# A change to a kernel

A Trainium2 kernel in raw Bass. Each change is traced through the code before it is run; then its result is given, and at the end why.

## The inputs

From the reference program:

~~~python
D_MODEL = 1024
BATCH = 1
SEQ = 128
DEPTH = 1
DEC_BATCH = 1
DEC_SEQ = 1024
PAST_LEN = 128
GRID_W = 64
POOL_GROUPS = 4
POOL_GROUP_DIM = D_MODEL // 8
POOL_DIM = POOL_GROUPS * POOL_GROUP_DIM
POOL_WINDOWS = (2, 4, 8, 16)
DN_HEADS = 8
DN_HEAD_DIM = D_MODEL // DN_HEADS
DN_DIM = DN_HEADS * DN_HEAD_DIM
CONV_K = 5
CHUNK = 64
N_BRANCH = 2
N_EXPERTS = 16
EXPERT_DIM = D_MODEL
EC_FACTOR = 2
EPS = 1e-6
OFF_POOL = 0
OFF_Q = OFF_POOL + POOL_DIM
OFF_K = OFF_Q + DN_DIM
OFF_V = OFF_K + DN_DIM
OFF_G = OFF_V + DN_DIM
OFF_BETA = OFF_G + DN_DIM
OFF_ALPHA = OFF_BETA + 2 * DN_HEADS
OFF_MERGE = OFF_ALPHA + 2 * DN_HEADS
IN_COLS = OFF_MERGE + N_BRANCH * D_MODEL
kernel_name = "hybrid_pool_deltanet_ec_diffusion_step"
_drawn_inputs = setup_inputs
def setup_inputs(seed: int = 0) -> dict:
    key = jax.random.key(seed)
    ks = jax.random.split(key, 26)
    f32 = jnp.float32
    def nrm(k, shape, scale):
        return jax.random.normal(k, shape, f32) * scale
    st_shape = (DEC_BATCH, DEPTH, DN_HEADS, DN_HEAD_DIM, DN_HEAD_DIM)
    a_log = jnp.log(jax.random.uniform(ks[10], (DEPTH, 2, DN_HEADS), f32, 1.0, 16.0))
    dt = jax.random.uniform(ks[11], (DEPTH, 2, DN_HEADS), f32, 1e-3, 1e-1)
    dt_bias = dt + jnp.log(-jnp.expm1(-dt))
    return {
        "x_prompt": nrm(ks[0], (BATCH, SEQ, D_MODEL), 1.0),
        "x_sample": nrm(ks[1], (DEC_BATCH, DEC_SEQ, D_MODEL), 1.0),
        "state_dn_fwd": nrm(ks[2], st_shape, 0.5),
        "state_dn_bwd": nrm(ks[3], st_shape, 0.5),
        "c": nrm(ks[4], (DEC_BATCH, D_MODEL), 1.0),
        "c_ctx": nrm(ks[5], (D_MODEL,), 1.0),
        "ada_w": nrm(ks[6], (DEPTH, D_MODEL, 6 * D_MODEL), 0.02),
        "ada_b": nrm(ks[7], (DEPTH, 6 * D_MODEL), 0.02),
        "norm1_g": 1.0 + nrm(ks[8], (DEPTH, D_MODEL), 0.05),
        "norm2_g": 1.0 + nrm(ks[9], (DEPTH, D_MODEL), 0.05),
        "w_in": nrm(ks[12], (DEPTH, D_MODEL, IN_COLS), D_MODEL ** -0.5),
        "pool_w": nrm(ks[13], (DEPTH, POOL_GROUPS, POOL_GROUP_DIM, POOL_GROUP_DIM), POOL_GROUP_DIM ** -0.5),
        "pool_scale": 1.0 + nrm(ks[14], (DEPTH, POOL_DIM), 0.1),
        "pool_proj": nrm(ks[15], (DEPTH, POOL_DIM, D_MODEL), POOL_DIM ** -0.5),
        "dn_conv": nrm(ks[16], (DEPTH, CONV_K, 3 * DN_DIM), CONV_K ** -0.5),
        "dn_a_log": a_log,
        "dn_dt_bias": dt_bias,
        "dn_onorm_g": 1.0 + nrm(ks[17], (DEPTH, DN_HEAD_DIM), 0.05),
        "dn_proj": nrm(ks[18], (DEPTH, DN_DIM, D_MODEL), DN_DIM ** -0.5),
        "w_out": nrm(ks[19], (DEPTH, D_MODEL, D_MODEL), D_MODEL ** -0.5),
        "router_w": nrm(ks[20], (DEPTH, D_MODEL, N_EXPERTS), D_MODEL ** -0.5),
        "exp_w_gate": nrm(ks[21], (DEPTH, N_EXPERTS, D_MODEL, EXPERT_DIM), D_MODEL ** -0.5),
        "exp_w_up": nrm(ks[22], (DEPTH, N_EXPERTS, D_MODEL, EXPERT_DIM), D_MODEL ** -0.5),
        "exp_w_down": nrm(ks[23], (DEPTH, N_EXPERTS, EXPERT_DIM, D_MODEL), EXPERT_DIM ** -0.5),
        "final_norm_g": 1.0 + nrm(ks[24], (D_MODEL,), 0.05),
    }
def setup_inputs(seed=0):
    import zlib
    import numpy as np
    out = dict(_drawn_inputs(seed))
    spreads = {}
    factors = {'state_dn_fwd': 6.441,
     'state_dn_bwd': 5.19,
     'norm2_g': 3.198,
     'pool_scale': 2.74,
     'dn_onorm_g': 7.294}
    for name, (base, spread) in spreads.items():
        noise = np.random.default_rng([zlib.crc32(name.encode()), seed]).standard_normal(out[name].shape)
        drawn = base * np.exp(spread * noise) if base else spread * noise
        out[name] = jnp.asarray(drawn.astype(out[name].dtype))
    for name, factor in factors.items():
        out[name] = (out[name] * factor).astype(out[name].dtype)
    return out
~~~

## The kernel

This version passes the check below. Parts that the changes do not touch are left out, as marked.

~~~python
from contextlib import ExitStack
import numpy as np
import concourse.bass as bass
from concourse import mybir
ALU = mybir.AluOpType
ACT = mybir.ActivationFunctionType
F32 = mybir.dt.float32
F16 = mybir.dt.float16
U32 = mybir.dt.uint32
AX_X = mybir.AxisListType.X
P = 128
D = 1024
KD = D // P
CTX, LAT = 128, 1024
T = CTX + LAT
NT = T // P
H = 8
# ... lines 18 to 23 left out
E = 16
CAP_L, CAP_C = 2 * LAT // E, 2 * CTX // E
CAP = CAP_L + CAP_C
NQ = 4
QD = D // NQ
QROWS = NQ * CAP_C
EPS = 1e-6
OFF_POOL = 0
# ... lines 32 to 37 left out
OFF_MERGE = OFF_ALPHA + 2 * H
# ... lines 39 to 41 left out
SIDE_LOOP = 2 * (H - 1)
PW = CTX + LAT + 4 * PAD
CW = PW - 2 * PAD
LAT0 = CTX + 2 * PAD
LN_EXP = "natural_log_exp_and_others"
ROW_ADA_B, ROW_NORM1, ROW_PSCALE, ROW_ONORM, ROW_CCTX, ROW_C = 0, 48, 56, 60, 61, 69
# ... lines 48 to 57 stand in the diff
def build(nc, a, out_p, out_s, out_sf, out_sb, dbg=None, stop=99):
    ctx = ExitStack()
    with ctx:
        sems = {}
        def sem(name):
            if name not in sems:
                sems[name] = ctx.enter_context(nc.semaphore(name))
            return sems[name]
        def reach(step):
            return sem(next(f"{e}_once" for e, steps in ONCE.items() if step in steps)), 1
        def at_step(step):
            e = next(e for e, steps in ONCE.items() if step in steps)
            return sem(f"{e}_once"), ONCE[e].index(step) + 1
        dve_steps = [0]
        WORDS = (nc.sbuf_usable_end - nc.sbuf_base) // 4 - 64
        arena = ctx.enter_context(nc.sbuf_tensor("arena", [P, WORDS], F32))
        banks = [ctx.enter_context(nc.psum_tensor(f"bank{i}", [P, 512], F32)) for i in range(8)]
        at_word = [0]
        def take(n):
            o = at_word[0]
            at_word[0] += n
            assert at_word[0] <= WORDS, (at_word[0], WORDS)
            return arena[:, o:o + n]
        mod_dram = nc.dram_tensor("mod_dram", (2, 6 * D), F32).ap()
        b_dram = nc.dram_tensor("b_dram", (H * P, T), F32).ap()
        g_dram = nc.dram_tensor("g_dram", (2 * H, T), F32).ap()
        h2_dram = nc.dram_tensor("h2_dram", (T, D), F32).ap()
        x2_dram = nc.dram_tensor("x2_dram", (T, D), F32).ap()
        side_dram = nc.dram_tensor("side_dram", (SIDE * P, T), F32).ap()
        ident, ones, tri_f, tri_b = (take(P) for _ in range(4))
# ... lines 88 to 99 left out
        PERSIST = at_word[0]
        hT = take(KD * T)
        hT3 = hT.rearrange("p (k t) -> p k t", k=KD)
        BT_AT = at_word[0]
# ... lines 104 to 106 left out
        at_word[0] = BT_AT
        x_all = take(NT * D).rearrange("p (t d) -> p t d", t=NT)
        at_word[0] = HEADS_AT
        ada_slot = [take(KD * D).rearrange("p (k n) -> p k n", k=KD) for _ in range(2)]
        rows_in = take(P)
# ... lines 112 to 176 left out
        def modulate_x(act):
            act.wait_ge(*at_step("modT_ready"))
            for j, (c, k, half_) in enumerate(H_USES):
                act.wait_ge(sem("xT_filled"), j + 1)
                n, at = (CTX, 0) if c == 0 else (512, CTX + 512 * half_)
# ... lines 182 to 205 left out
            nc.tensor.transpose(banks[0][:, 128:128 + CONV_ROWS], convr_in[0:CONV_ROWS, :], ident[0:CONV_ROWS, 0:CONV_ROWS]).then_inc(*reach("cols_T"))
# ... lines 207 to 210 left out
            nc.tensor.transpose(banks[0][:, 256:288], mod_r1[0:32, :], ident[0:32, 0:32]).then_inc(*reach("mod1_T"))
# ... lines 212 to 235 left out
            nc.tensor.transpose(banks[0][:, 0:2 * KD], mod_r2[0:2 * KD, :], ident[0:2 * KD, 0:2 * KD]).then_inc(*reach("mod2_T"))
# ... lines 237 to 259 left out
        def dve1(dve):
            n = dve_steps
            def step(ins):
                n[0] += 1
                ins.then_inc(sem("dve_step"), 1)
                dve.wait_ge(sem("dve_step"), n[0])
# ... lines 266 to 323 left out
        at_word[0] = BT_AT
# ... lines 325 to 329 left out
        half = lambda: v3(take(T // 2).bitcast(F16))
        grow = [take(T) for _ in range(2)]
# ... lines 332 to 341 left out
        S = [[take(P) for _ in range(2)] for _ in range(2)]
# ... lines 343 to 346 left out
        HEADS_END = at_word[0]
        at_word[0] = BT_AT + ATTN_AT
        bT3 = take(KD * T).rearrange("p (k t) -> p k t", k=KD)
        at_word[0] = BT_AT
# ... lines 351 to 380 left out
        SPAN = ((0, CTX), (CTX, 512), (CTX + 512, 512))
# ... lines 382 to 395 left out
        def project(pe, h, order, name, k):
            span = int(name[1])
            at, n = SPAN[span]
            place = order.index(name) + 1 if order is FIRST else unit_at(h, name)
            if k == 0:
                if span == 0:
                    if name[0] in MAT:
                        pe.wait_ge(sem(f"w_in{MAT[name[0]]}"), 16 if order is FIRST else 16 * (h + 2))
                    else:
                        x = "ABCDEF".index(name[0])
                        pe.wait_ge(sem(f"w_side_in{x % 2}"), 16 * (h + 1 + x // 2))
                if not (order is FIRST and place <= 2):
                    pe.wait_ge(sem("pj_drained"), place - 2)
            w = w_head[MAT[name[0]]] if name[0] in MAT else w_side["ABCDEF".index(name[0]) % 2]
            ins = nc.tensor.matmul(unit_bank(order, name)[:, 0:n], w[:, k, :], hT3[:, k, at:at + n], start=(k == 0), stop=(k == KD - 1))
            if k == KD - 1:
                ins.then_inc(sem("pj_filled"), 1)
# ... lines 413 to 419 left out
        def evac_unit(act, h, order, name, place=None):
            span = int(name[1])
            at, n = SPAN[span]
# ... lines 423 to 430 left out
            else:
# ... lines 432 to 434 left out
                dst = side[x % 2][:, at:at + n]
            nc.scalar.activation(dst, bank[:, 0:n], ACT.Copy).then_inc(sem("pj_drained"), 1)
        def load_side(sp, tile):
            col = OFF_MERGE + tile * P if not (isinstance(tile, int) and tile >= 2 * KD) else OFF_POOL + (tile - 2 * KD) * P
            par = tile % 2 if isinstance(tile, int) else None
            sp.dma_start(w_side[par], a["w_in"][0].rearrange("(k p) n -> p k n", p=P)[:, :, col:col + P]).then_inc(sem(f"w_side_in{par}"), 16)
        def load_side_loop(sp, h, x):
            sp.dma_start(w_side[x], a["w_in"][0].rearrange("(k p) n -> p k n", p=P)[:, :, bass.ds(OFF_MERGE + (2 * h + x) * P, P)]).then_inc(sem(f"w_side_in{x}"), 16)
        def store_side(sp, h, name, tile, x):
            sp.wait_ge(sem("pj_drained"), unit_at(h, name))
            rows = side_dram[tile * P:(tile + 1) * P, :] if isinstance(tile, int) else side_dram[bass.ds(tile * P, P), :]
            sp.dma_start(rows, side[x]).then_inc(sem(f"side_out{x}"), 16)
        def load_w(sp, h, j):
            off = (OFF_Q, OFF_K, OFF_V, OFF_G)[j]
# ... lines 449 to 456 stand in the diff
                sp.dma_start((out_sf, out_sb)[d].rearrange("b l h k v -> (b l h k) v")[bass.ds(h * P, P), :], S[d][0]).then_inc(sem(f"S_out{d}"), 16)
        def store_b(sp, h):
            sp.wait_ge(sem("b_ready"), h + 1)
            sp.dma_start(b_dram[bass.ds(h * P, P), :], kq_flat[1]).then_inc(sem("b_out"), 16)
        def sync4(sp):
# ... lines 462 to 502 left out
        def body_pe(pe, h, last_h=False):
# ... lines 504 to 521 left out
            for d, name in enumerate(("kk", "kq")):
                if d == 1:
                    pe.wait_ge(sem("q_normed"), h + 1)
                for g in range(3):
                    drained(pe, h, d, name, g)
                    for i in range(3):
                        at = tcol(3 * g + i)
# ... lines 529 to 579 left out
            scan_fills = [(t, i) for t in range(NT) for i in range(3)]
            scan_fills = [scan_fills[j * len(scan_fills) // n_fills] for j in range(n_fills)]
            for t in range(NT):
                for d in range(2):
                    s, ti = S[d][min(t, 1)], tile_at(d, t)
# ... lines 585 to 591 stand in the diff
                    pe.wait_ge(sem(f"R_ready{d}"), h * NT + t + 1)
                    nc.tensor.matmul(TRI[d][1][:, 0:P], Yf[d][:, tile_at(d, t), :], scan[:, 0, d, :], start=True, stop=True).then_inc(sem(f"vn_filled{d}"), 1)
                fill(scan_fills.count((t, 1)))
                for d in range(2):
                    s, ti = S[d][min(t, 1)], tile_at(d, t)
# ... lines 597 to 600 left out
                    nc.tensor.matmul(TRI[d][2][:, 0:P], grow[d][:, ti * P:(ti + 1) * P], s, start=True, stop=False)
# ... lines 602 to 605 left out
            for g in range(3):
                for i in range(3):
                    last = nc.tensor.transpose(TRI[0][g][:, i * P:(i + 1) * P], kq[0][:, 3 * g + i, :], ident)
# ... lines 609 to 611 left out
        def body_act(act, h, last_h=False):
# ... lines 613 to 615 left out
            def silu(j):
# ... lines 617 to 626 left out
                else:
# ... lines 628 to 630 left out
                    nc.scalar.activation(dm_flat[j][:, CTX:T], qkvg[j][:, LAT0:LAT0 + LAT], ACT.Square).then_inc(sem("sq_ready"), 1)
# ... lines 632 to 641 left out
            for d in range(2):
                for b, (at, n) in enumerate(SPAN):
                    filled(act, h, d, ("nq", "nk")[d], b)
                    nc.scalar.activation(dm_flat[d][:, at:at + n], TRI[d][b][:, 0:n], ACT.Ln, bias=eps_c).then_inc(sem(f"drained{d}_act"), 1)
# ... lines 646 to 677 left out
            for lv, b in enumerate(LEVELS):
# ... lines 679 to 681 left out
                done = (("B2",), ("C0",), ("C1",), (), ("C2",), ()) if last_h else (("A2",), (), ("v1",), ("v2",), (), ("B1",))
# ... lines 683 to 702 left out
            nc.scalar.activation(orow, orow, ACT.Exp, scale=-0.5).then_inc(sem("o_rstd"), 1)
        def conv_tap(dve, h, j, tap):
# ... lines 705 to 708 left out
            w = conv_w[:, bass.ds(tap * 3 * H + j * H + h, 1)]
            if tap == 0:
                ins = nc.vector.tensor_scalar(qkvg[j][:, 0:CW], raw[j][:, 0:CW], w, None, ALU.mult)
            else:
                ins = nc.vector.scalar_tensor_tensor(qkvg[j][:, 0:CW], raw[j][:, tap:tap + CW], w, qkvg[j][:, 0:CW], ALU.mult, ALU.add)
            ins.then_inc(sem("tap_done" if tap < TAPS - 1 else "conv_done"), 1)
        def body_dve(dve, h, last_h=False):
            for tap in range(TAPS):
                conv_tap(dve, h, 1, tap)
            for d, name in ((1, "k_normed"), (0, "q_normed")):
                dve.wait_ge(sem("rnorm"), 2 * h + 2 - d)
                nc.vector.tensor_tensor(qkvg[d][:, 0:CTX], qkvg[d][:, 0:CTX], dm_flat[d][:, 0:CTX], ALU.mult)
                nc.vector.tensor_tensor(qkvg[d][:, LAT0:LAT0 + LAT], qkvg[d][:, LAT0:LAT0 + LAT], dm_flat[d][:, CTX:T], ALU.mult).then_inc(sem(name), 1)
            for g in range(3):
# ... lines 723 to 729 stand in the diff
                                                   tab["gc"][:, t, bass.ds(h + d * H, 1)], 0.0, ALU.subtract, ALU.min)
                last.then_inc(sem("gdiff"), 1)
            for d in range(2):
                dve.wait_ge(sem("decay_masked"), 2 * h + d + 1)
                all_drained(dve, h, 0, "kk")
                for g in range(3):
                    nc.vector.tensor_tensor(Yf[d][:, 3 * g:3 * g + 3, :], kq[0][:, 3 * g:3 * g + 3, :], dm[d][:, 3 * g:3 * g + 3, :], ALU.mult).then_inc(sem("lt_ready"), 1)
            for d in range(2):
                nc.vector.tensor_copy(Xs[d], ident_h.unsqueeze(1).to_broadcast([P, NT, P])).then_inc(sem("X_eye"), 1)
            for d in range(2):
                for g in range(3):
                    filled(dve, h, d, "LT", g)
                    nc.vector.tensor_tensor(Yf[d][:, 3 * g:3 * g + 3, :], TRI[d][g][:, 0:384].rearrange("p (t c) -> p t c", t=3),
                                            tab["nbeta"][:, 3 * g:3 * g + 3, bass.ds(h + d * H, 1)].to_broadcast([P, 3, P]), ALU.mult).then_inc(sem(f"drained{d}_dve"), 1)
            for d in range(2):
                dve.wait_ge(sem("grow_exp"), 2 * h + d + 1)
                nc.vector.tensor_tensor(grow[d][:, 0:CTX], qT[:, 0:CTX], grow[d][:, 0:CTX], ALU.mult)
                nc.vector.tensor_tensor(grow[d][:, CTX:T], qT[:, LAT0:LAT0 + LAT], grow[d][:, CTX:T], ALU.mult).then_inc(sem("qd_ready"), 1)
            dve.wait_ge(sem("X_eye"), 2 * h + 2)
            for d in range(2):
                for g in range(3):
                    dve.wait_ge(sem("nL_ready"), 6 * h + 3 * d + g + 1)
                    alone(dve)
                    nc.vector.copy_predicated(Xs[d][:, 3 * g:3 * g + 3, :], masks[:, d, 0, :].unsqueeze(1).to_broadcast([P, 3, P]), nL[d][:, 3 * g:3 * g + 3, :]).then_inc(sem("X_init"), 1)
# ... lines 754 to 766 left out
            for d in range(2):
                for g in range(3):
                    filled(dve, h, d, "fix", g)
                    nc.vector.tensor_tensor(flat(Yf[d], g), TRI[d][g][:, 0:384], flat(Ys[d], g), ALU.add).then_inc(sem(f"drained{d}_dve"), 1)
            for d in range(2):
                dve.wait_ge(sem("vb_ready"), 2 * h + d + 1)
            for t in range(NT):
                for d in range(2):
                    ti = tile_at(d, t)
                    dve.wait_ge(sem(f"kS_filled{d}"), h * NT + t + 1)
                    nc.vector.scalar_tensor_tensor(scan[:, 0, d, :], TRI[d][0][:, 0:P], tab["nbeg"][:, ti, bass.ds(h + d * H, 1)],
                                                   vb[d][:, ti, :], ALU.mult, ALU.add).then_inc(sem(f"R_ready{d}"), 1)
                if not last_h:
                    conv_tap(dve, h + 1, 2 * (t // TAPS), t % TAPS)
                for d in range(2):
# ... lines 782 to 784 left out
                    nc.vector.scalar_tensor_tensor(s, s, tab["dl"][:, ti, bass.ds(h + d * H, 1)], TRI[d][0][:, 0:P], ALU.mult, ALU.add).then_inc(sem(f"S_upd{d}"), 1)
# ... lines 786 to 794 left out
            for g in range(3):
# ... lines 796 to 799 left out
                else:
                    at = tcol(3 * g)
# ... lines 802 to 859 left out
        def _(sp):
# ... lines 861 to 866 left out
        def _(pe):
# ... lines 868 to 876 left out
        def _(act):
# ... lines 878 to 885 left out
        def _(dve):
# ... lines 887 to 898 left out
        def _(pool):
# ... lines 900 to 903 left out
def later(nc, a, v, out_p, out_s, dbg, stop):
    dve_steps = v["dve_steps"]
    alone, reach, at_step = v["alone"], v["reach"], v["at_step"]
    sem, take, at_word, banks, arena = v["sem"], v["take"], v["at_word"], v["banks"], v["arena"]
    ident, cols, modT3, small, eps_c = v["ident"], v["cols"], v["modT3"], v["small"], v["eps_c"]
    hT3 = v["hT3"]
    bT3, w_dn = v["bT3"], v["w_dn"]
    HEADS_END, BT_AT, PERSIST = v["HEADS_END"], v["BT_AT"], v["PERSIST"]
    mod_dram, h2_dram, x2_dram, side_dram = v["mod_dram"], v["h2_dram"], v["x2_dram"], v["side_dram"]
    COLS = ((0, CTX), (CTX, 512), (CTX + 512, 512))
    OPEN_AT = BT_AT + 2 * KD * 512
    BT_FROM = BT_AT + v["ATTN_AT"]
    BACK_AT = BT_FROM + KD * T
    at_word[0] = PERSIST
    mixT = take(KD * T)
    mixT3 = mixT.rearrange("p (k t) -> p k t", k=KD)
    assert at_word[0] <= BT_AT
    at_word[0] = OPEN_AT
# ... lines 922 to 930 left out
    at_word[0] = OPEN_AT
    w_outs = take(KD * D).rearrange("p (k n) -> p k n", k=KD)
    assert at_word[0] <= BT_FROM
    NL = 4
    at_word[0] = BACK_AT
# ... lines 936 to 939 left out
    router = take(KD * E).rearrange("p (k e) -> p k e", k=KD)
    assert BACK_AT + 4 * T <= HEADS_END - 2 * T - 2 * KD * P - 4 * P
    at_word[0] = BT_AT
    w_pp = take(NG * D).rearrange("p (g n) -> p g n", g=NG)
    NTC = 3
    CH = T // NTC
# ... lines 946 to 983 left out
    def pe5(pe):
        pe.wait_ge(sem("b_ready"), H)
        pe.wait_ge(sem("b_in"), 16)
        for n in range(MIX_UNITS):
            dt, c = n // NTC, n % NTC
            half, col = dt // 4, (dt % 4) * P
# ... lines 990 to 1032 left out
        for b, (at, n) in enumerate(COLS):
# ... lines 1034 to 1044 left out
    def dve5(dve):
        n = dve_steps
        def step(ins):
            n[0] += 1
            ins.then_inc(sem("dve_step"), 1)
            dve.wait_ge(sem("dve_step"), n[0])
# ... lines 1051 to 1081 left out
        def means(g):
# ... lines 1083 to 1097 left out
            nc.vector.tensor_tensor(mean, mean, u, ALU.subtract).then_inc(sem("pool_in_ready"), 1)
# ... lines 1099 to 1105 left out
        nc.vector.memset(ctxbuf[0], 0.0).then_inc(*reach("halo_zero"))
# ... lines 1107 to 1115 left out
    def dve6(dve):
        def mix_a(n):
# ... lines 1118 to 1122 left out
            nc.vector.tensor_tensor(g_, g_, banks[n % RING][:, 0:CH], ALU.mult).then_inc(sem("mix_prod"), 1)
        def mix_sum(n):
            dt, c = (n - MIX_UNITS) // NTC, n % NTC
            dve.wait_ge(sem("mix_prod"), n - MIX_UNITS + 1)
            at = dt * T + c * CH
            nc.vector.tensor_tensor(mixT[:, at:at + CH], mixT[:, at:at + CH], sg[dt % NL][:, c * CH:(c + 1) * CH], ALU.add).then_inc(sem("mix_drained"), 1)
        for n in range(MIX_UNITS, 2 * MIX_UNITS):
            mix_a(n)
# ... lines 1131 to 1136 stand in the diff
    XR = 2
    x_t = [take(D) for _ in range(XR)]
    assert at_word[0] <= BACK_AT
    at_word[0] = BACK_AT
    h2_t = [take(D) for _ in range(XR)]
    prod = [take(D) for _ in range(XR)]
    h2T = [take(D).rearrange("p (k t) -> p k t", k=KD) for _ in range(XR)]
    assert at_word[0] <= BACK_AT + 2 * NG * T
    st7 = small[:, 5:8]
    ssum = [small[:, 8 + i:9 + i] for i in range(2)]
    rstd = [small[:, 10 + i:11 + i] for i in range(2)]
    lnb = [small[:, 12 + i:13 + i] for i in range(2)]
# ... lines 1149 to 1295 stand in the diff
    w_unit = [take(KD * HALF).rearrange("p (k n) -> p k n", k=KD) for _ in range(NU)]
    xs_l, xs_c = take(D), take(QD)
    xsT = take(KD * CAP).rearrange("p (k c) -> p k c", k=KD)
    hid = take(KD * CAP).rearrange("p (k c) -> p k c", k=KD)
    sil = [take(CAP) for _ in range(2)]
    ysT = take(KD * CAP_L).rearrange("p (k c) -> p k c", k=KD)
    ys_l, ys_c = take(D), take(QD)
    NJ = QD // P
    xsT_c = xsT[:, :, CAP_L:CAP].rearrange("p (q j) c -> p q j c", q=NQ)
    ysT_c = take(KD * CAP_C).rearrange("p (j r) -> p j r", j=NJ)
    WMATS = ((0, 0), (1, 0), (0, 1), (1, 1), (2, 0), (2, 1))
    def load_unit(sp, e, u_):
        m, half = WMATS[u_]
        src = a[("exp_w_gate", "exp_w_up", "exp_w_down")[m]][0].rearrange("e k n -> (e k) n")[bass.ds(e * D, D), half * HALF:(half + 1) * HALF]
        sp.dma_start(w_unit[u_], src.rearrange("(k p) n -> p k n", p=P)).then_inc(sem(f"unit_in{u_}"), 16)
    def sync9(sp):
        sp.wait_ge(sem("logits_filled"), NT)
        for s in range(XR):
            n_s = len(range(s, NT, XR))
            sp.wait_ge(sem(f"x1_out{s}"), 16 * n_s)
            sp.wait_ge(sem(f"h2_out{s}"), 16 * n_s)
        for u_ in range(NU):
            load_unit(sp, 0, u_)
        with sp.Fori(0, E - 1) as e:
            for name, units in (("gu_filled", (0, 1, 2, 3)), ("dn_filled", (4, 5))):
                for u_ in units:
                    half = WMATS[u_][1]
                    sp.wait_ge(sem(name), e * KD + (half + 1) * (KD // 2))
                    load_unit(sp, e + 1, u_)
    def gather(pool, e):
        pool.wait_ge(sem("gather_idx"), e + 1)
        alone(pool)
        nc.gpsimd.indirect_dma_start(xs_l, None, h2_dram, bass.IndirectOffsetOnAxis(ap=idx_now[0][:, 0:1], axis=0)).then_inc(sem("xs_in"), 16)
        nc.gpsimd.indirect_dma_start(xs_c[0:QROWS, :], None, h2_quarters, bass.IndirectOffsetOnAxis(ap=idx_now[0][0:QROWS, 1:2], axis=0)).then_inc(sem("xs_in"), 16)
    def scatter(pool, e):
        pool.wait_ge(sem("ys_ready"), e + 1)
        alone(pool)
        nc.gpsimd.indirect_dma_start(x2_dram, bass.IndirectOffsetOnAxis(ap=idx_now[1][:, 0:1], axis=0), ys_l, None, compute_op=ALU.add).then_inc(sem("scattered"), 16)
        nc.gpsimd.indirect_dma_start(x2_quarters, bass.IndirectOffsetOnAxis(ap=idx_now[1][0:QROWS, 1:2], axis=0), ys_c[0:QROWS, :], None, compute_op=ALU.add).then_inc(sem("scattered"), 16)
# ... lines 1335 to 1337 left out
    def pool9(pool):
        for s in range(XR):
            n_s = len(range(s, NT, XR))
            pool.wait_ge(sem(f"x1_out{s}"), 16 * n_s)
            pool.wait_ge(sem(f"h2_out{s}"), 16 * n_s)
# ... lines 1343 to 1350 left out
    def turn_in(pe, e, first=False):
# ... lines 1352 to 1368 left out
    def body9_pe(pe, e, first=False, last_e=False):
        pe.wait_ge(sem("xsT_ready"), e + 1)
        for f in range(KD):
            half, col = f // 4, (f % 4) * P
# ... lines 1373 to 1384 left out
        for dt in range(KD):
            half, col = dt // 4, (dt % 4) * P
# ... lines 1387 to 1396 left out
        body9_pe(pe, 0, first=True)
# ... lines 1398 to 1432 left out
        for half in range(2):
# ... lines 1434 to 1436 left out
    def body9_dve(dve, e, first=False, last_e=False):
# ... lines 1438 to 1450 left out
        body9_dve(dve, 0, first=True)
# ... lines 1452 to 1455 left out
    at_word[0] = ROUTE_END
# ... lines 1457 to 1461 left out
    def sync10(sp):
        sp.wait_ge(sem("scattered"), 32 * E)
        sp.dma_start(fin_row, a["final_norm_g"].rearrange("(o d) -> o d", o=1).to_broadcast([P, D])).then_inc(sem("fin_in"), 16)
        for t in range(NT):
            if t >= 3:
                sp.wait_ge(sem("yf_ready"), t - 2)
            sp.dma_start(xf[t % 3], x2_dram[t * P:(t + 1) * P, :]).then_inc(sem(f"xf_in{t % 3}"), 16)
# ... lines 1469 to 1480 left out
    def act10(act):
        act.preload_act_table_set(LN_EXP)
        for t in range(NT):
# ... lines 1484 to 1488 left out
            nc.scalar.activation(frs[:, t:t + 1], fln[:, t:t + 1], ACT.Exp, scale=-0.5).then_inc(sem("frs_ready"), 1)
    def dve10(dve):
        dve.wait_ge(sem("fin_in"), 16)
        for t in range(NT):
# ... lines 1493 to 1495 left out
            nc.vector.scalar_tensor_tensor(yf[t % 3], xf[t % 3], frs[:, t:t + 1], fin_row, ALU.mult, ALU.mult).then_inc(sem("yf_ready"), 1)
# ... lines 1497 to 1513 left out
        if stop >= 9:
            pe9(pe)
    def f_act(act):
        if stop >= 5:
            act5(act)
# ... lines 1519 to 1526 stand in the diff
    def f_dve(dve):
        if stop >= 5:
            dve5(dve)
        if stop >= 6:
            dve6(dve)
            dve7(dve)
        if stop >= 8:
            dve8(dve)
# ... lines 1535 to 1541 left out
_INS = ["x_prompt", "x_sample", "state_dn_fwd", "state_dn_bwd", "c", "c_ctx", "ada_w", "ada_b", "norm1_g",
        "norm2_g", "w_in", "pool_w", "pool_scale", "pool_proj", "dn_conv", "dn_a_log", "dn_dt_bias",
        "dn_onorm_g", "dn_proj", "w_out", "router_w", "exp_w_gate", "exp_w_up", "exp_w_down", "final_norm_g"]
_OUTS = [(1, CTX, D), (1, LAT, D), (1, 1, H, P, P), (1, 1, H, P, P)]
# ... lines 1546 to 1575 left out
~~~

## The check

Each version is built for the chip and then run in the instruction-level simulator with its race detector on. The run must end, and the outputs must be finite and agree with the reference within bounds. A version can fail by a data race, a semaphore race, a deadlock, NaN or inf, wrong values, a read of memory that it has not written, or a refusal by the build. The simulator fills memory that was never written with NaN and refuses most reads of bytes that still belong to an earlier tile.

## Change 1, to the kernel above

~~~diff
--- before.py
+++ after.py
@@ -48,10 +48,10 @@
 N_ROWS = 77
 CONV_ROWS = TAPS * 3 * H
 ONCE = {
-    "pe": ["cols_T", "mod1_T", "bd_filled", "bd_T", "gsum_filled", "gT_filled", "mod2_T", "affT_filled", "topkT_filled"],
-    "act": ["silu_c_ready", "x_std", "sig_exp", "softplus_ln", "g_exp", "route_exp"],
+    "pe": ["cols_T", "mod1_T", "bd_filled", "bd_T", "gsum_filled", "gT_filled", "mod2_T", "topkT_filled"],
+    "act": ["silu_c_ready", "x_std", "sig_exp", "softplus_ln", "g_exp"],
     "dve": ["cols_ready", "x_rstd", "modT_ready", "bdT_ready", "absz", "g_ready", "gc_ready",
-            "gT_ready", "gate2_ready", "halo_zero", "amp2_ready", "route_shift", "aff_ready", "topk_ready", "routes_ready"],
+            "gT_ready", "gate2_ready", "halo_zero", "amp2_ready", "topk_ready", "routes_ready"],
 }
 def tcol(t):
     return 0 if t == 0 else LAT0 + (t - 1) * P
@@ -449,8 +449,8 @@
             sp.dma_start(w_head[j], a["w_in"][0].rearrange("(k p) n -> p k n", p=P)[:, :, bass.ds(off + h * P, P)]).then_inc(sem(f"w_in{j}"), 16)
         def load_decay_and_state(sp, h):
             for d in range(2):
-                sp.dma_start(grow[d], g_dram[bass.ds(h + d * H, 1), :].to_broadcast([P, T])).then_inc(sem(f"grow_in{d}"), 16)
-                sp.dma_start(S[d][1], (a["state_dn_fwd"], a["state_dn_bwd"])[d].rearrange("b l h k v -> (b l h k) v")[bass.ds(h * P, P), :]).then_inc(sem(f"S_in{d}"), 16)
+                sp.dma_start(grow[d], g_dram[bass.ds(h + d * H, 1), :].to_broadcast([P, T])).then_inc(sem(f"head_in{d}"), 16)
+                sp.dma_start(S[d][1], (a["state_dn_fwd"], a["state_dn_bwd"])[d].rearrange("b l h k v -> (b l h k) v")[bass.ds(h * P, P), :]).then_inc(sem(f"head_in{d}"), 16)
         def store_states(sp, h):
             for d in range(2):
                 sp.wait_ge(sem(f"S_upd{d}"), h * (NT + 1) + 2)
@@ -585,7 +585,7 @@
                     at = tcol(ti)
                     pe.wait_ge(sem(f"S_upd{d}"), h * (NT + 1) + t + 1)
                     if t == 1:
-                        pe.wait_ge(sem(f"S_in{d}"), 16 * h + 16)
+                        pe.wait_ge(sem(f"head_in{d}"), 32 * h + 32)
                     nc.tensor.matmul(TRI[d][0][:, 0:P], kT[:, at:at + P], s, start=True, stop=True).then_inc(sem(f"kS_filled{d}"), 1)
                 fill(scan_fills.count((t, 0)))
                 for d in range(2):
@@ -723,7 +723,7 @@
                 filled(dve, h, 1, "vT", g)
                 nc.vector.tensor_copy(flat(vtok, g), TRI[1][g][:, 0:384]).then_inc(sem("drained1_dve"), 1)
             for d in range(2):
-                dve.wait_ge(sem(f"grow_in{d}"), 16 * h + 16)
+                dve.wait_ge(sem(f"head_in{d}"), 32 * h + 32)
                 dve.wait_ge(sem("q_normed" if d == 0 else "k_normed"), h + 1)
                 for t in range(NT):
                     last = nc.vector.tensor_scalar(dm_flat[d][:, t * P:(t + 1) * P], grow[d][:, t * P:(t + 1) * P],
@@ -1131,6 +1131,24 @@
             if n > MIX_UNITS:
                 mix_sum(n - 1)
         mix_sum(2 * MIX_UNITS - 1)
+    at_word[0] = BT_AT
+    routing = {n: take(NT * E) for n in ("logit", "aff")}
+    mx, sm = take(NT), take(NT)
+    affT = take(T)
+    vals3 = [take(CAP_L), take(CAP_L), take(CAP_C)]
+    idxu3 = [take(CAP_L).bitcast(U32), take(CAP_L).bitcast(U32), take(CAP_C).bitcast(U32)]
+    idxf3 = [take(CAP_L), take(CAP_L), take(CAP_C)]
+    turned_v, turned_i = (take(CAP_L).rearrange("p (r j) -> p r j", j=8) for _ in range(2))
+    AFF_BANK = (banks[7][:, 0:512], banks[7][:, 0:512], banks[6][:, 256:384])
+    gates_l, gates_c, idx_l, idx_c = take(E), take(E), take(E).bitcast(U32), take(E).bitcast(U32)
+    vals_q, idx_q = take(NQ * CAP_C), take(NQ * CAP_C)
+    h2_quarters = h2_dram.rearrange("t (q c) -> (t q) c", q=NQ)
+    x2_quarters = x2_dram.rearrange("t (q c) -> (t q) c", q=NQ)
+    idx_now = [take(4).bitcast(U32) for _ in range(2)]
+    ROUTE_AT, ROUTE_END = BT_AT, at_word[0]
+    assert ROUTE_END <= OPEN_AT
+    lg3 = routing["logit"].rearrange("p (t e) -> p t e", t=NT)
+    af3 = routing["aff"].rearrange("p (t e) -> p t e", t=NT)
     at_word[0] = BT_FROM
     row = {n: [take(D) for _ in range(2)] for n in ("gate1", "amp2", "shift2")}
     norm2_row = take(D)
@@ -1149,147 +1167,210 @@
     def x_tile(t):
         return a["x_prompt"][0] if t == 0 else a["x_sample"][0, (t - 1) * P:t * P, :]
     MIX_ALL = 2 * MIX_UNITS
+    TILE = tuple(range(1, NT)) + (0,)
+    ROWS_ALL = 16 * 8
+    AHEAD = 5
+    NL2 = NT // 2
+    GROUPS = (range(0, NL2), range(NL2, 2 * NL2), range(2 * NL2, NT))
+    GROUP_AT = (0, NL2 * P, 2 * NL2 * P)
     def sync7(sp):
         sp.wait_ge(sem("br_filled"), MIX_UNITS)
         for c in range(2):
             for i, n in ((2, "gate1"), (4, "amp2"), (3, "shift2")):
                 sp.dma_start(row[n][c], mod_dram[c:c + 1, i * D:(i + 1) * D].to_broadcast([P, D])).then_inc(sem("rows_in"), 16)
         sp.dma_start(norm2_row, a["norm2_g"].to_broadcast([P, D])).then_inc(sem("rows_in"), 16)
-        sp.dma_start(router, a["router_w"][0].rearrange("(k p) e -> p k e", p=P)).then_inc(sem("router_in"), 16)
-        for t in range(XR):
-            sp.dma_start(x_t[t % XR], x_tile(t)).then_inc(sem(f"xt_in{t % XR}"), 16)
-        for t in range(NT):
-            sp.wait_ge(sem("x1_ready"), t + 1)
-            sp.dma_start(x2_dram[t * P:(t + 1) * P, :], x_t[t % XR]).then_inc(sem(f"x1_out{t % XR}"), 16)
-            sp.wait_ge(sem("h2_ready"), t + 1)
-            sp.dma_start(h2_dram[t * P:(t + 1) * P, :], h2_t[t % XR]).then_inc(sem(f"h2_out{t % XR}"), 16)
-            if t + XR < NT:
-                sp.wait_ge(sem(f"x1_out{t % XR}"), 16 * (t // XR + 1))
-                sp.dma_start(x_t[t % XR], x_tile(t + XR)).then_inc(sem(f"xt_in{t % XR}"), 16)
+        sp.dma_start(router, a["router_w"][0].rearrange("(k p) e -> p k e", p=P)).then_inc(sem("rows_in"), 16)
+        for i in range(XR):
+            sp.dma_start(x_t[i % XR], x_tile(TILE[i])).then_inc(sem(f"xt_in{i % XR}"), 16)
+        for i in range(NT):
+            t = TILE[i]
+            sp.wait_ge(sem("x1_ready"), i + 1)
+            sp.dma_start(x2_dram[t * P:(t + 1) * P, :], x_t[i % XR]).then_inc(sem(f"x1_out{i % XR}"), 16)
+            sp.wait_ge(sem("h2_ready"), i + 1)
+            sp.dma_start(h2_dram[t * P:(t + 1) * P, :], h2_t[i % XR]).then_inc(sem(f"h2_out{i % XR}"), 16)
+            if i + XR < NT:
+                sp.wait_ge(sem(f"x1_out{i % XR}"), 16 * (i // XR + 1))
+                sp.dma_start(x_t[i % XR], x_tile(TILE[i + XR])).then_inc(sem(f"xt_in{i % XR}"), 16)
     def pe7(pe):
         pe.wait_ge(sem("w_out_in"), 16)
         pe.wait_ge(sem("mix_drained"), MIX_ALL)
-        def project(t):
-            if t >= 2:
-                pe.wait_ge(sem("y_drained"), t - 1)
-            for half in range(2):
-                for k in range(KD):
-                    last = nc.tensor.matmul(banks[2 * (t % 2) + half][:, 0:512], mixT3[:, k, t * P:(t + 1) * P], w_outs[:, k, half * 512:(half + 1) * 512], start=(k == 0), stop=(k == KD - 1))
-            last.then_inc(sem("y_filled"), 1)
-        project(0)
-        pe.wait_ge(sem("router_in"), 16)
-        for t in range(NT):
-            if t + 1 < NT:
-                project(t + 1)
-            pe.wait_ge(sem("h2_ready"), t + 1)
-            if t > 0:
-                pe.wait_ge(sem("h2T_ready"), t)
+        def project(i, half):
+            t = TILE[i]
+            if i >= 2 and half == 0:
+                pe.wait_ge(sem("y_drained"), i - 1)
             for k in range(KD):
-                last = nc.tensor.transpose(banks[4 + k // 4][:, (k % 4) * P:(k % 4 + 1) * P], h2_t[t % XR][:, k * P:(k + 1) * P], ident)
+                last = nc.tensor.matmul(banks[2 * (i % 2) + half][:, 0:512], mixT3[:, k, t * P:(t + 1) * P], w_outs[:, k, half * 512:(half + 1) * 512], start=(k == 0), stop=(k == KD - 1))
+            if half == 1:
+                last.then_inc(sem("y_filled"), 1)
+        def turn_affinities(g):
+            pe.wait_ge(sem("aff_ready"), g + 1)
+            for n, i in enumerate(GROUPS[g]):
+                last = nc.tensor.transpose(AFF_BANK[g][0:E, n * P:(n + 1) * P], af3[:, i, :], ident)
+            last.then_inc(sem("affT_filled"), 1)
+        def last_latent():
+            return 2 * NL2 - 1
+        project(0, 0)
+        project(0, 1)
+        pe.wait_ge(sem("rows_in"), 16 * 8)
+        def turn_h2(i):
+            pe.wait_ge(sem("h2_ready"), i + 1)
+            if i > 0:
+                pe.wait_ge(sem("h2T_ready"), i)
+            for k in range(KD):
+                last = nc.tensor.transpose(banks[4 + k // 4][:, (k % 4) * P:(k % 4 + 1) * P], h2_t[i % XR][:, k * P:(k + 1) * P], ident)
             last.then_inc(sem("h2T_filled"), 1)
-            pe.wait_ge(sem("h2T_ready"), t + 1)
+            pe.wait_ge(sem("h2T_ready"), i + 1)
             for k in range(KD):
-                last = nc.tensor.matmul(banks[6][:, t * E:(t + 1) * E], h2T[t % XR][:, k, :], router[:, k, :], start=(k == 0), stop=(k == KD - 1))
+                last = nc.tensor.matmul(banks[6][:, i * E:(i + 1) * E], h2T[i % XR][:, k, :], router[:, k, :], start=(k == 0), stop=(k == KD - 1))
             last.then_inc(sem("logits_filled"), 1)
+        for i in range(NT):
+            if i + 1 < NT:
+                project(i + 1, 0)
+                if i == NL2:
+                    turn_affinities(0)
+                if i != last_latent():
+                    project(i + 1, 1)
+            turn_h2(i)
+            if i == last_latent():
+                project(i + 1, 1)
+                turn_affinities(1)
+        turn_affinities(2)
     def act7(act):
         act.preload_act_table_set(LN_EXP)
         for t in range(NT):
+            if t == 2 * NL2:
+                routes_exp(act, 1)
             act.wait_ge(sem("x1_ready"), t + 1)
             nc.scalar.activation(prod[t % XR], x_t[t % XR], ACT.Square, accum_out=ssum[t % 2]).then_inc(sem("act7"), 1)
             act.wait_ge(sem("act7"), 2 * t + 1)
             nc.scalar.activation(lnb[t % 2], ssum[t % 2], ACT.Ln, scale=1.0 / D, bias=eps_c).then_inc(sem("act7"), 1)
             act.wait_ge(sem("act7"), 2 * t + 2)
             nc.scalar.activation(rstd[t % 2], lnb[t % 2], ACT.Exp, scale=-0.5).then_inc(sem("rstd2"), 1)
+            if t == NL2:
+                routes_exp(act, 0)
             act.wait_ge(sem("h2T_filled"), t + 1)
             for i in range(2):
                 last = nc.scalar.activation(h2T[t % XR][:, 4 * i:4 * i + 4, :].rearrange("p k t -> p (k t)"), banks[4 + i][:, 0:512], ACT.Copy)
             last.then_inc(sem("h2T_ready"), 1)
+        routes_exp(act, 2)
+    def routes_exp(act, g):
+        act.wait_ge(sem("route_shift"), g + 1)
+        nc.scalar.activation(af3[:, GROUPS[g][0]:GROUPS[g][-1] + 1, :], lg3[:, GROUPS[g][0]:GROUPS[g][-1] + 1, :], ACT.Exp).then_inc(sem("route_exp"), 1)
     def dve7(dve):
-        dve.wait_ge(sem("rows_in"), 16 * 7)
-        for c in range(2):
-            last = nc.vector.scalar_tensor_tensor(row["amp2"][c], row["amp2"][c], 1.0, norm2_row, ALU.add, ALU.mult)
-        last.then_inc(*reach("amp2_ready"))
-        dve.wait_ge(*at_step("amp2_ready"))
-        for t in range(NT):
-            c, s = min(t, 1), t % XR
-            dve.wait_ge(sem("y_filled"), t + 1)
-            if t >= 2:
-                dve.wait_ge(sem("rstd2"), t - 1)
-            for half in range(2):
-                last = nc.vector.tensor_tensor(prod[s][:, half * 512:(half + 1) * 512], banks[2 * (t % 2) + half][:, 0:512], row["gate1"][c][:, half * 512:(half + 1) * 512], ALU.mult)
-            last.then_inc(sem("y_drained"), 1)
-            dve.wait_ge(sem("y_drained"), t + 1)
-            dve.wait_ge(sem(f"xt_in{s}"), 16 * (t // XR + 1))
-            nc.vector.tensor_tensor(x_t[s], x_t[s], prod[s], ALU.add).then_inc(sem("x1_ready"), 1)
-            dve.wait_ge(sem("rstd2"), t + 1)
-            if t >= XR:
-                dve.wait_ge(sem(f"h2_out{s}"), 16 * (t // XR))
-                dve.wait_ge(sem("h2T_filled"), t - 1)
-            nc.vector.scalar_tensor_tensor(h2_t[s], x_t[s], rstd[t % 2], row["amp2"][c], ALU.mult, ALU.mult).then_inc(sem("h2_scaled"), 1)
-            dve.wait_ge(sem("h2_scaled"), t + 1)
-            nc.vector.tensor_tensor(h2_t[s], h2_t[s], row["shift2"][c], ALU.add).then_inc(sem("h2_ready"), 1)
-    at_word[0] = PERSIST
-    routing = {n: take(NT * E) for n in ("logit", "aff")}
-    mx, sm = take(NT), take(NT)
-    affT = take(T)
-    work = take(T)
-    vals, idxu, idxf = take(CAP), take(CAP).bitcast(U32), take(CAP)
-    gates_l, gates_c, idx_l, idx_c = take(E), take(E), take(E).bitcast(U32), take(E).bitcast(U32)
-    vals_q, idx_q = take(NQ * CAP_C), take(NQ * CAP_C)
-    h2_quarters = h2_dram.rearrange("t (q c) -> (t q) c", q=NQ)
-    x2_quarters = x2_dram.rearrange("t (q c) -> (t q) c", q=NQ)
-    idx_now = [take(4).bitcast(U32) for _ in range(2)]
-    ROUTE_END = at_word[0]
-    lg3 = routing["logit"].rearrange("p (t e) -> p t e", t=NT)
-    af3 = routing["aff"].rearrange("p (t e) -> p t e", t=NT)
-    def dve8(dve):
         n = dve_steps
         def step(ins):
             n[0] += 1
             ins.then_inc(sem("dve_step"), 1)
             dve.wait_ge(sem("dve_step"), n[0])
-        dve.wait_ge(sem("logits_filled"), NT)
-        lps = banks[6][:, 0:NT * E].rearrange("p (t e) -> p t e", t=NT)
-        step(nc.vector.tensor_reduce(mx, lps, AX_X, ALU.max))
-        nc.vector.tensor_tensor(lg3, lps, mx.unsqueeze(2).to_broadcast([P, NT, E]), ALU.subtract).then_inc(*reach("route_shift"))
-        dve.wait_ge(*at_step("route_exp"))
-        step(nc.vector.tensor_reduce(sm, af3, AX_X, ALU.add))
-        step(nc.vector.reciprocal(sm, sm))
-        nc.vector.tensor_tensor(af3, af3, sm.unsqueeze(2).to_broadcast([P, NT, E]), ALU.mult).then_inc(*reach("aff_ready"))
-        dve.wait_ge(*at_step("affT_filled"))
-        for b in range(3):
-            last = nc.vector.tensor_copy(affT[0:E, b * 384:(b + 1) * 384], banks[b][0:E, 0:384])
+        dve.wait_ge(sem("rows_in"), ROWS_ALL)
+        for c in range(2):
+            last = nc.vector.scalar_tensor_tensor(row["amp2"][c], row["amp2"][c], 1.0, norm2_row, ALU.add, ALU.mult)
+        last.then_inc(*reach("amp2_ready"))
+        dve.wait_ge(*at_step("amp2_ready"))
+        def residual(i):
+            c, s = min(TILE[i], 1), i % XR
+            dve.wait_ge(sem("y_filled"), i + 1)
+            if i >= 2:
+                dve.wait_ge(sem("rstd2"), i - 1)
+            for half in range(2):
+                last = nc.vector.tensor_tensor(prod[s][:, half * 512:(half + 1) * 512], banks[2 * (i % 2) + half][:, 0:512], row["gate1"][c][:, half * 512:(half + 1) * 512], ALU.mult)
+            last.then_inc(sem("y_drained"), 1)
+            dve.wait_ge(sem("y_drained"), i + 1)
+            dve.wait_ge(sem(f"xt_in{s}"), 16 * (i // XR + 1))
+            nc.vector.tensor_tensor(x_t[s], x_t[s], prod[s], ALU.add).then_inc(sem("x1_ready"), 1)
+        def normed(i):
+            c, s = min(TILE[i], 1), i % XR
+            dve.wait_ge(sem("rstd2"), i + 1)
+            if i >= XR:
+                dve.wait_ge(sem(f"h2_out{s}"), 16 * (i // XR))
+                dve.wait_ge(sem("h2T_filled"), i - 1)
+            nc.vector.scalar_tensor_tensor(h2_t[s], x_t[s], rstd[i % 2], row["amp2"][c], ALU.mult, ALU.mult).then_inc(sem("h2_scaled"), 1)
+            dve.wait_ge(sem("h2_scaled"), i + 1)
+            nc.vector.tensor_tensor(h2_t[s], h2_t[s], row["shift2"][c], ALU.add).then_inc(sem("h2_ready"), 1)
+        def shift_logits(g):
+            at, to = GROUPS[g][0], GROUPS[g][-1] + 1
+            dve.wait_ge(sem("logits_filled"), to)
+            lps = banks[6][:, 0:NT * E].rearrange("p (t e) -> p t e", t=NT)[:, at:to, :]
+            step(nc.vector.tensor_reduce(mx[:, at:to], lps, AX_X, ALU.max))
+            nc.vector.tensor_tensor(lg3[:, at:to, :], lps, mx[:, at:to].unsqueeze(2).to_broadcast([P, to - at, E]), ALU.subtract).then_inc(sem("route_shift"), 1)
+        def affinities(g):
+            at, to = GROUPS[g][0], GROUPS[g][-1] + 1
+            dve.wait_ge(sem("route_exp"), g + 1)
+            step(nc.vector.tensor_reduce(sm[:, at:to], af3[:, at:to, :], AX_X, ALU.add))
+            step(nc.vector.reciprocal(sm[:, at:to], sm[:, at:to]))
+            nc.vector.tensor_tensor(af3[:, at:to, :], af3[:, at:to, :], sm[:, at:to].unsqueeze(2).to_broadcast([P, to - at, E]), ALU.mult).then_inc(sem("aff_ready"), 1)
+        def take_affinities(g):
+            dve.wait_ge(sem("affT_filled"), g + 1)
+            n_tok = len(GROUPS[g]) * P
+            step(nc.vector.tensor_copy(affT[0:E, GROUP_AT[g]:GROUP_AT[g] + n_tok], AFF_BANK[g][0:E, 0:n_tok]))
+        def top_round(g, r):
+            row_ = affT[0:E, GROUP_AT[g]:GROUP_AT[g] + len(GROUPS[g]) * P]
+            cap = CAP_C if g == 2 else CAP_L
+            o = CAP_L - 8 * (r + 1) if g == 1 else 8 * r
+            step(nc.vector.max(vals3[g][0:E, o:o + 8], row_))
+            step(nc.vector.max_index(idxu3[g][0:E, o:o + 8], vals3[g][0:E, o:o + 8], row_))
+            if r < cap // 8 - 1:
+                step(nc.vector.match_replace(row_, vals3[g][0:E, o:o + 8], row_, -1.0))
+        rounds = CAP_L // 8
+        done = 0
+        for i in range(NT):
+            residual(i)
+            if i == NL2:
+                shift_logits(0)
+            normed(i)
+            if i == NL2:
+                affinities(0)
+            if i == NL2 + 1:
+                take_affinities(0)
+            if NL2 + 1 <= i < 2 * NL2 - 1:
+                for r in range(done, min(done + AHEAD, rounds)):
+                    top_round(0, r)
+                done = min(done + AHEAD, rounds)
+            if i == 2 * NL2 - 1:
+                for r in range(done, rounds):
+                    top_round(0, r)
+                step(nc.vector.tensor_copy(idxf3[0][0:E, :], idxu3[0][0:E, :]))
+                shift_logits(1)
+                affinities(1)
+        take_affinities(1)
+        shift_logits(2)
+        affinities(2)
+        for r in range(rounds):
+            top_round(1, r)
+        take_affinities(2)
+        for r in range(CAP_C // 8):
+            top_round(2, r)
+        step(nc.vector.tensor_copy(idxf3[1][0:E, :], idxu3[1][0:E, :]))
+        step(nc.vector.tensor_copy(idxf3[2][0:E, :], idxu3[2][0:E, :]))
+        for j in range(8):
+            nc.vector.tensor_copy(turned_v[0:E, :, 7 - j], vals3[1][0:E, :].rearrange("p (r j) -> p r j", j=8)[:, :, j])
+            last = nc.vector.tensor_copy(turned_i[0:E, :, 7 - j], idxf3[1][0:E, :].rearrange("p (r j) -> p r j", j=8)[:, :, j])
         step(last)
-        for at, n_tok, cap, col in ((CTX, LAT, CAP_L, 0), (0, CTX, CAP_C, CAP_L)):
-            row_ = affT[0:E, at:at + n_tok]
-            for r in range(cap // 8):
-                o = col + 8 * r
-                step(nc.vector.max(vals[0:E, o:o + 8], row_))
-                step(nc.vector.max_index(idxu[0:E, o:o + 8], vals[0:E, o:o + 8], row_))
-                if r < cap // 8 - 1:
-                    step(nc.vector.match_replace(row_, vals[0:E, o:o + 8], row_, -1.0))
-        step(nc.vector.tensor_copy(idxf[0:E, :], idxu[0:E, :]))
+        first = idxf3[1]
+        tv, ti_ = (x.rearrange("p r j -> p (r j)") for x in (turned_v, turned_i))
+        step(nc.vector.tensor_tensor(first[0:E, :], vals3[0][0:E, :], tv[0:E, :], ALU.is_ge))
+        step(nc.vector.tensor_scalar(ti_[0:E, :], ti_[0:E, :], float(NL2 * P), None, ALU.add))
+        step(nc.vector.tensor_tensor(idxf3[0][0:E, :], idxf3[0][0:E, :], ti_[0:E, :], ALU.subtract))
+        step(nc.vector.tensor_tensor(idxf3[0][0:E, :], idxf3[0][0:E, :], first[0:E, :], ALU.mult))
+        step(nc.vector.tensor_tensor(idxf3[0][0:E, :], idxf3[0][0:E, :], ti_[0:E, :], ALU.add))
+        nc.vector.tensor_scalar(idxf3[0][0:E, :], idxf3[0][0:E, :], float(CTX), None, ALU.add)
+        nc.vector.tensor_tensor(vals3[0][0:E, :], vals3[0][0:E, :], tv[0:E, :], ALU.max)
         for q in range(NQ):
-            nc.vector.tensor_copy(vals_q[0:E, q * CAP_C:(q + 1) * CAP_C], vals[0:E, CAP_L:CAP])
-            nc.vector.tensor_scalar(idx_q[0:E, q * CAP_C:(q + 1) * CAP_C], idxf[0:E, CAP_L:CAP], float(NQ), float(q), ALU.mult, ALU.add)
-        nc.vector.tensor_scalar(idxf[0:E, 0:CAP_L], idxf[0:E, 0:CAP_L], float(CTX), None, ALU.add).then_inc(*reach("topk_ready"))
+            nc.vector.tensor_copy(vals_q[0:E, q * CAP_C:(q + 1) * CAP_C], vals3[2][0:E, :])
+            last = nc.vector.tensor_scalar(idx_q[0:E, q * CAP_C:(q + 1) * CAP_C], idxf3[2][0:E, :], float(NQ), float(q), ALU.mult, ALU.add)
+        last.then_inc(*reach("topk_ready"))
+    at_word[0] = ROUTE_END
+    def dve8(dve):
         dve.wait_ge(*at_step("topkT_filled"))
         nc.vector.tensor_copy(gates_l, banks[3][:, 0:E])
         nc.vector.tensor_copy(gates_c[0:QROWS, :], banks[3][0:QROWS, E:2 * E])
         nc.vector.tensor_copy(idx_l, banks[3][:, 2 * E:3 * E])
         nc.vector.tensor_copy(idx_c[0:QROWS, :], banks[3][0:QROWS, 3 * E:4 * E]).then_inc(*reach("routes_ready"))
-    def act8(act):
-        act.wait_ge(*at_step("route_shift"))
-        nc.scalar.activation(routing["aff"], routing["logit"], ACT.Exp).then_inc(*reach("route_exp"))
     def pe8(pe):
-        pe.wait_ge(*at_step("aff_ready"))
-        for t in range(NT):
-            last = nc.tensor.transpose(banks[t // 3][0:E, (t % 3) * P:(t % 3 + 1) * P], af3[:, t, :], ident)
-        last.then_inc(*reach("affT_filled"))
         pe.wait_ge(*at_step("topk_ready"))
-        nc.tensor.transpose(banks[3][:, 0:E], vals[0:E, 0:CAP_L], ident[0:E, 0:E])
+        nc.tensor.transpose(banks[3][:, 0:E], vals3[0][0:E, :], ident[0:E, 0:E])
         nc.tensor.transpose(banks[3][0:QROWS, E:2 * E], vals_q[0:E, :], ident[0:E, 0:E])
-        nc.tensor.transpose(banks[3][:, 2 * E:3 * E], idxf[0:E, 0:CAP_L], ident[0:E, 0:E])
+        nc.tensor.transpose(banks[3][:, 2 * E:3 * E], idxf3[0][0:E, :], ident[0:E, 0:E])
         nc.tensor.transpose(banks[3][0:QROWS, 3 * E:4 * E], idx_q[0:E, :], ident[0:E, 0:E]).then_inc(*reach("topkT_filled"))
     NU = 6
     HALF = D // 2
@@ -1519,8 +1600,6 @@
         if stop >= 6:
             act6(act)
             act7(act)
-        if stop >= 8:
-            act8(act)
         if stop >= 9:
             act9(act)
             act10(act)
~~~

### Trace

1. Hunks in order.
- ONCE loses `affT_filled`, `route_exp`, `route_shift` and `aff_ready`.
- `grow_in{d}` and `S_in{d}` become `head_in{d}`, with waits of 32h+32 on PE and DVE.
- The routing buffers move from PERSIST to BT_AT, split per group. AFF_BANK uses bank 7 and bank 6 columns 256:384.
- `router_in` folds into `rows_in` (128). Tiles run in TILE order 1..8, 0.
- `pe7`, `act7` and `dve7` take in softmax, transposes and top-k for three groups (0..3, 4..7, 8). Two latent lists are merged.
- `dve8` and `pe8` shrink and `act8` goes. The expert buffers start at the new ROUTE_END.

2. ONCE order. The remaining DVE steps run `amp2_ready` (dve7), `topk_ready` (end of dve7), `routes_ready` (dve8), which matches the list. PE ends with `mod2_T`, `topkT_filled`. The ACT list loses only its last entry. The once-counts agree with program order.

3. `head_in{d}`. Each head adds 16 for grow and 16 for S, so head 0 gives 32, head 3 gives 128 and head 7 gives 256. Can 32h+32 be met by a half-landed pair plus a later head? Head h+1 may overwrite grow only after the scan of head h has read it through `grow[d][:, ti * P:...]`, and the PE wait at t == 1 and the DVE wait both precede those reads. The issuing lines of sync4 are left out, but both DMAs sit in one function. Only the full count releases either reader, as the Trainium skill's DMA page demands. No early release is visible.

4. `rows_in`: 6 rows, norm2 and router make 8 DMAs, 128. DVE waits for ROWS_ALL = 128 and PE for 16*8. Both are full totals, so the router has landed before the first logits matmul.

5. Space. CAP_L = 128 and CAP_C = 16. The words are 288 + 18 + 1152 + 272*3 + 256 + 64 + 128 + 8 = 2730, below the 8192 of `assert ROUTE_END <= OPEN_AT`. The expert set adds about 30.9k words above BT_AT+2730. PERSIST is not printed in full, so the total cannot be formed; the arena holds roughly 53k words.

6. Who owned BT_AT..BT_AT+2730? `w_pp` starts there and is read by the PE mix matmuls. The first routing write is `mx`, after `logits_filled` >= 4, which PE raises after those matmuls, and PE matmuls complete in order. mixT stays at PERSIST, outside the new buffers, so projections of tiles 5..8 still read intact data.

7. Does loading `w_unit` from ROUTE_END hit live stage-7 data? It spans 24576 words over w_outs, the rows, x_t and possibly h2_t. sync9 waits for `logits_filled` NT plus all x1_out and h2_out. `logits_filled` 9 follows project(8,1), the h2_ready 9 chain (DVE row and x_t reads, and through rstd2 the ACT square) and the PE reads of h2T and router. Afterwards DVE and ACT touch only routing buffers, which lie below ROUTE_END. That closes it.

8. PE, DVE and ACT at i = 4. PE: project(5,0) needs y_drained 4, met by residual(3); then turn_affinities(0) waits for aff_ready 1. DVE: residual(4) needs y_filled 5, raised by project(4,1) in trip 3; shift_logits(0) needs logits_filled 4, raised in trip 3; normed(4) needs rstd2 5, raised by ACT before routes_exp(0). ACT then meets route_shift 1, and route_exp 1 frees affinities(0). PE goes on to project(5,1) and turn_h2(4), which frees ACT's h2T_filled 5. No cycle here.

9. First trip, i = 0: project(0), project(1), turn_h2(0) on h2_ready 1; the chain is the plain one. Trips 5 and 6: DVE takes affT_filled 1 at i = 5 and runs rounds 0..4, then 5..9. Round 10 onwards is at i = 7.

10. i = 7: PE runs project(8,0) on y_drained 7, turn_h2(7), project(8,1), then waits for aff_ready 2. DVE, after normed(7) and rounds 10..15, needs logits_filled 8, which is raised. ACT, at the top of t = 8, runs routes_exp(1) before x1_ready 9. DVE affinities(1) follows, then residual(8) on y_filled 9, already issued. PE turn_h2(8) follows h2_ready 9, ACT ends t = 8 and routes_exp(2) meets route_shift 3. turn_affinities(2) gets aff_ready 3. The schedule ends.

11. Bank 6: can DVE read logits while PE writes there? shift_logits(0) reads columns 0:64; the next PE write is tile 4's logits, behind h2_ready 5, which DVE raises after that read in its strict FIFO. shift_logits(1) precedes normed(8), which gates tile 8's logits. shift_logits(2) precedes aff_ready 3, which gates the transpose into 256:384. Every pair on the bank is ordered.

12. Bank 7: group 1's transposes wait for aff_ready 2, raised after take_affinities(0) has been stepped. Banks 0..3 keep the y_drained rule; `i >= 2 and half == 0` covers half 1 as well, since y_drained is raised after both halves. `start` on a bank clears bits only while no group is open there, because each accumulation runs k = 0..7 unbroken.

13. Ring slots under TILE. x_t, h2_t and h2T are indexed by i everywhere, DRAM rows by TILE[i]. `c = min(TILE[i], 1)` gives 0 only at i = 8. The x_t reload is issued after h2_ready i+1 and x1_out. Expected x1_out counts stay 5 and 4.

14. Indices. Slot i holds latent token i*128+p, so group 0 indexes 0..511 and group 1 adds NL2*P = 512, then CTX = 128. Context rows are 0..127 with no shift. Right rows.

15. Merge. Group 1's rank 8r+j lies at block 15-r, and turned to 7-j: position 120-8r+7-j = 127-rank, so ascending. Elementwise max of a descending and an ascending 128-list yields exactly the top 128 of the union. The index is (a-b)*first+b with b = ti+512, exact in fp32. Each expert's order of tokens changes, but gates and indices move together, and the scatter adds by unique index.

16. RAW inside the merge. `step(last)` waits on the final turned_i copy; the earlier copies are complete by FIFO. `first` reuses idxf3[1] after those reads. The final +CTX and the max write disjoint buffers whose inputs are stepped; `topk_ready` on the last idx_q op covers them all for PE. Operands start at partition 0, so no quadrant mismatch arises.

17. Semaphores: four new names, three fewer by merging, so one more in all; the existing total is not printed. Unprinted users of `vals`, `idxf` or `grow_in` are not assumed.

18. Weighing: no certain fault appears. The riskiest new access is DVE reading bank 6 mid-loop, closed by `dve.wait_ge(sem("logits_filled"), to)` together with the later `h2_ready` gate. Leftover risk lies in the unseen arena total, the semaphore count and the left-out sync4. The forecast is that the version passes.

Verdict before the run: it passes the check (chance of passing: 84 in 100).

### Result

The version passed the check. It also gave the right result on a Trainium2 chip.

## Why change 1 passed

A near version deadlocked:

~~~text
DeadlockException: Deadlock detected!
simulate(): machine quiescent with 24 timeline(s) still parked — deadlock:
  core 0 I-374: parked on SemWait { wait: SyncWait { sync_type: semaphore, id: 154, ant_name: Some("x1_ready"), wait_mode: sem_ge_imm, wait_value: Some(9), wait_reg: None }, receive_overhead_ns: 0 }
  core 0 I-3893: parked on SemWait { wait: SyncWait { sync_type: semaphore, id: 212, ant_name: Some("aff_ready"), wait_mode: sem_ge_imm, wait_value: Some(2), wait_reg: None }, receive_overhead_ns: 29 }
[cut]
~~~

From that version to this one:

~~~diff
--- before.py
+++ after.py
@@ -1239,4 +1239,6 @@
         act.preload_act_table_set(LN_EXP)
         for t in range(NT):
+            if t == 2 * NL2:
+                routes_exp(act, 1)
             act.wait_ge(sem("x1_ready"), t + 1)
             nc.scalar.activation(prod[t % XR], x_t[t % XR], ACT.Square, accum_out=ssum[t % 2]).then_inc(sem("act7"), 1)
@@ -1251,5 +1253,4 @@
                 last = nc.scalar.activation(h2T[t % XR][:, 4 * i:4 * i + 4, :].rearrange("p k t -> p (k t)"), banks[4 + i][:, 0:512], ACT.Copy)
             last.then_inc(sem("h2T_ready"), 1)
-        routes_exp(act, 1)
         routes_exp(act, 2)
     def routes_exp(act, g):
~~~

The tightest place is the trip for `i == 2 * NL2 - 1`. There DVE runs `affinities(1)`, which waits for `route_exp` 2, before the next trip's `residual(8)` raises `x1_ready` 9. ACT must therefore run the second exponential before it waits for `x1_ready` 9. The lines `if t == 2 * NL2:` and `routes_exp(act, 1)`, placed ahead of `act.wait_ge(sem("x1_ready"), t + 1)`, do that. `shift_logits(1)` has by then raised `route_shift` 2 without needing anything from trip 8.

The near version called `routes_exp(act, 1)` only after the loop. ACT waited at t = 8 for `x1_ready` 9, and DVE waited for `route_exp` 2, which only that later call could raise. The message shows I-374 parked on `x1_ready` 9, likely that ACT wait or the store wait in `sync7`, and I-3893 parked on `aff_ready` 2, which fits PE in `turn_affinities(1)`. The DVE wait falls in the cut part, so its place in the cycle is read from the code.

The deciding rule comes from the code: each queue meets its waits in written order, so a wait cannot be met by an increment that stands behind it in a cycle.

The trace in hindsight. The forecast was right. Step 10 decided it: it puts `routes_exp(1)` before `x1_ready` 9 and `residual(8)` after `affinities(1)`, the exact order the near version broke. Step 18 still named the bank 6 read as riskiest and passed over this order.

Step 3 is false in "the PE wait at t == 1 and the DVE wait both precede those reads": at t = 0 PE already reads `grow[d]` in the `TRI[d][2]` matmul, before that wait. The DVE `head_in` wait comes earlier and covers it.

Step 3 also rested on left-out `sync4` lines, and step 17 on an unprinted total. The build and run settle the doubts about the arena and the semaphore count, and the race detector found nothing in the `head_in` loads.

To carry over. When a stage is woven into a software-pipelined loop across queues, check on each queue that the call answering another engine's wait stands before the wait for that engine's next trip, above all around the last trip.
